# A change to a kernel

A Trainium2 kernel in raw Bass. Each change is traced through the code before it is run; then its result is given, and at the end why.

## The inputs

From the reference program:

~~~python
D_MODEL = 1024
BATCH = 1
SEQ = 2048
DEPTH = 1
D_MIX = D_MODEL
GLA_HEADS = 4
GLA_DV = 128
GLA_DK = 64
GLA_KEY = GLA_HEADS * GLA_DK
GLA_VAL = GLA_HEADS * GLA_DV
GATE_RANK = 16
GATE_TAU = 16.0
CHUNK = 64
CONV_CH = D_MIX - GLA_VAL
CONV_GROUPS = 8
CONV_W = 31
D_FF = 4 * D_MODEL
EPS = 1e-6
OFF_Q = 0
OFF_K = OFF_Q + GLA_KEY
OFF_V = OFF_K + GLA_KEY
OFF_G = OFF_V + GLA_VAL
OFF_A = OFF_G + GLA_VAL
OFF_C = OFF_A + GATE_RANK
D_IN = OFF_C + 2 * CONV_CH
kernel_name = "hybrid_gla_conformer_conv_block"
_drawn_inputs = setup_inputs
def setup_inputs(seed: int = 0) -> dict:
    key = jax.random.key(seed)
    ks = jax.random.split(key, 16)
    f32 = jnp.float32
    nrm = lambda k, shape, s: jax.random.normal(k, shape, f32) * s
    return {
        "x": jax.random.normal(ks[0], (BATCH, SEQ, D_MODEL), f32),
        "norm1_g": 1.0 + nrm(ks[1], (DEPTH, D_MODEL), 0.02),
        "w_in": nrm(ks[2], (DEPTH, D_MODEL, D_IN), D_MODEL ** -0.5),
        "w_gate_up": nrm(ks[3], (DEPTH, GATE_RANK, GLA_KEY), GATE_RANK ** -0.5),
        "b_gate": nrm(ks[4], (DEPTH, GLA_KEY), 0.1),
        "gla_norm_g": 1.0 + nrm(ks[5], (DEPTH, GLA_DV), 0.02),
        "conv_w": nrm(ks[6], (DEPTH, CONV_W, CONV_CH), CONV_W ** -0.5),
        "conv_b": nrm(ks[7], (DEPTH, CONV_CH), 0.02),
        "conv_norm_g": 1.0 + nrm(ks[8], (DEPTH, CONV_CH), 0.02),
        "conv_norm_b": nrm(ks[9], (DEPTH, CONV_CH), 0.02),
        "w_out": nrm(ks[10], (DEPTH, D_MIX, D_MODEL), D_MIX ** -0.5),
        "norm2_g": 1.0 + nrm(ks[11], (DEPTH, D_MODEL), 0.02),
        "w_mlp_in": nrm(ks[12], (DEPTH, D_MODEL, D_FF), D_MODEL ** -0.5),
        "w_mlp_out": nrm(ks[13], (DEPTH, D_FF, D_MODEL), D_FF ** -0.5),
        "final_norm_g": 1.0 + nrm(ks[14], (D_MODEL,), 0.02),
    }
def setup_inputs(seed=0):
    import zlib
    import numpy as np
    out = dict(_drawn_inputs(seed))
    spreads = {}
    factors = {'norm1_g': 2.837,
     'b_gate': 3.227,
     'gla_norm_g': 6.154,
     'conv_b': 12.181,
     'conv_norm_g': 46.253,
     'conv_norm_b': 46.171,
     'norm2_g': 9.822,
     'final_norm_g': 8.237}
    for name, (base, spread) in spreads.items():
        noise = np.random.default_rng([zlib.crc32(name.encode()), seed]).standard_normal(out[name].shape)
        drawn = base * np.exp(spread * noise) if base else spread * noise
        out[name] = __import__('jax').numpy.asarray(drawn.astype(out[name].dtype))
    for name, factor in factors.items():
        out[name] = (out[name] * factor).astype(out[name].dtype)
    return out
~~~

## The kernel

This version passes the check below. Parts that the changes do not touch are left out, as marked.

~~~python
from contextlib import ExitStack
import concourse.bass as bass
from concourse import mybir
F32 = mybir.dt.float32
F32R = mybir.dt.float32r
BF16 = mybir.dt.bfloat16
I32 = mybir.dt.int32
ALU = mybir.AluOpType
ACT = mybir.ActivationFunctionType
P = 128
D_MODEL = 1024
SEQ = 2048
HEADS = 4
DV = 128
DK = 64
KEY = HEADS * DK
VAL = HEADS * DV
RANK = 16
TAU = 16.0
CONV_CH = D_MODEL - VAL
CONV_GROUP = CONV_CH // 8
TAPS = 31
HALO = TAPS - 1
D_FF = 4 * D_MODEL
EPS = 1e-6
OFF_Q = 0
OFF_K = OFF_Q + KEY
OFF_V = OFF_K + KEY
OFF_G = OFF_V + VAL
OFF_A = OFF_G + VAL
OFF_C = OFF_A + RANK
KT = D_MODEL // P
BLK = 512
NB = SEQ // BLK
TT = BLK // P
CT = CONV_CH // P
PAIRS = HEADS // 2
LEVELS = [64, 32, 16, 8, 4, 2, 1]
NL = len(LEVELS)
NE = NL + 2
UNIT = 512
STAGES = 4
SLOTS = 4
CONV_UNITS = 2 * 2 * CT
FRONT_UNITS = CONV_UNITS + 2 * (KEY // P) * 2 + KT + 2 * HEADS
OUT_UNITS = 2 * KT
BLOCK_UNITS = FRONT_UNITS + OUT_UNITS
OUT_END = BLOCK_UNITS - CONV_UNITS
HALF = 1024
NH = SEQ // HALF
HT = HALF // P
FC = 256
FT = FC // P
NF = D_FF // FC
def three_products(nc, out, w_hi, w_lo, x_hi, x_lo, first, last):
    nc.tensor.matmul(out, w_hi, x_hi, start=first, stop=False)
    nc.tensor.matmul(out, w_hi, x_lo, start=False, stop=False)
    return nc.tensor.matmul(out, w_lo, x_hi, start=False, stop=last)
def block_steps(mix, nxt):
    before = (lambda *x: [x]) if mix else (lambda *x: [])
    unit = 0
    def take(name, arg, n):
        nonlocal unit
        unit += n
        return (name, arg, unit - n, n)
# ... lines 66 to 120 left out
    at = fill[0][2]
# ... lines 122 to 159 left out
EARLY_STEPS = 2
EARLY_TAPS = 16
ALL_TAPS = TAPS * CT
V_GLA = 13
GLA_SPAN = 8
GLA_SPAN_SHORT = 5.5
GN_UNITS = [0.5, 2, 3.6]
CN_UNITS = [2, 4, 5, 6, 7, 8, 9, 11, 13]
def mixer_block(nc, x, norm1_g, w_in, w_gate_up, b_gate, gla_norm_g, conv_w, conv_b,
                conv_norm_g, conv_norm_b, w_out, h_dram):
    with ExitStack() as ctx:
        def sb(name, shape, dt=F32):
            return ctx.enter_context(nc.sbuf_tensor(name, shape, dt))
        def sem(name):
            return ctx.enter_context(nc.semaphore(name))
# ... lines 175 to 228 left out
        acc = ctx.enter_context(nc.psum_tensor("acc", [P, 8, 512], F32))
# ... lines 230 to 278 left out
        FIRST = first_steps()
        START = block_steps(False, True)
        BODY = block_steps(True, True)
        END = block_steps(True, False)
        LAST = last_steps()
        def base(b):
            if isinstance(b, int) and b <= 0:
                return 0 if b < 0 else CONV_UNITS
            return b * BLOCK_UNITS if not (isinstance(b, int) and b == NB) else NB * BLOCK_UNITS - OUT_UNITS
        def run(eng, do):
            for s in FIRST:
                do(s, -1)
            for s in START:
                do(s, 0)
            with eng.Fori(1, NB - 1) as b:
                for s in BODY:
                    do(s, b)
            for s in END:
                do(s, NB - 1)
            for s in LAST:
                do(s, NB)
        LAST_UNIT = NB * BLOCK_UNITS
        assert all(n % STAGES == 0 for n in (CONV_UNITS, FRONT_UNITS, OUT_UNITS))
        LOWS = 2 * TT
        def first(b):
            return isinstance(b, int) and b <= 0
        def pair(step):
            return range(step[1] * 2, step[1] * 2 + 2)
# ... lines 307 to 309 left out
        h_t = h_dram.rearrange("(n p) d -> p n d", p=P)
# ... lines 311 to 323 left out
        STREAMS = [sources(steps) for steps in (FIRST, START, BODY, END, LAST)]
        assert [len(u) for u in STREAMS] == [CONV_UNITS, FRONT_UNITS, BLOCK_UNITS, OUT_END, OUT_UNITS]
        @block.sync
        def _(sp):
            def load(n, src, before):
                if before is not None:
                    sp.wait_ge(w_lo_ok, before)
                dst = w_raw[:, n % STAGES, :]
                if len(src.shape) == 3:
                    dst = dst.rearrange("p (k e) -> p k e", e=P)
                sp.dma_start(dst, src).then_inc(w_ld[n % STAGES], 16)
            def load_ahead(b, i):
                n = i + SLOTS + STAGES
# ... lines 337 to 344 left out
            def x_load(b, t):
                if not (isinstance(b, int) and b == 0 and t < 2):
                    sp.wait_ge(xt_pe, b * 2 * TT + 2 * (t - 1))
                if isinstance(b, int):
                    src = x_t[:, b * TT + t, :]
                else:
                    src = x_t[:, bass.ds(b * TT + t, 1), :].rearrange("p a d -> p (a d)")
                sp.dma_start(x_nat[:, t % 2, :], src).then_inc(x_ld[t % 2], 16)
            def tok(ap, b, half):
                if isinstance(b, int):
                    return ap[:, b * TT:b * TT + TT, half * 512:half * 512 + 512]
                return ap[:, bass.ds(b * TT, TT), half * 512:half * 512 + 512]
            def res_load(m, half):
                sp.wait_ge(h_st, (m * 2 + half + 1) * 16)
                if half == 0:
                    sp.wait_ge(x_ssq, NB * TT if isinstance(m, int) else (m + 3) * TT)
                sp.dma_start(res[:, :, :], tok(x_t, m, half)).then_inc(res_ld, 16)
            def h_store(m, half):
                sp.wait_ge(sum_ok, m * LOWS + (half + 1) * TT)
                sp.dma_start(tok(h_t, m, half), res[:, :, :]).then_inc(h_st, 16)
# ... lines 365 to 396 left out
            def mk(ins):
                n_made[0] += 1
                ins.then_inc(made, 1)
# ... lines 400 to 430 left out
            def split_lo(g, slot, stage):
                pool.wait_ge(w_hi_ok, g + 1)
                nc.gpsimd.tensor_tensor(w_lo[:, slot, :], w_raw[:, stage, :], w_hi[:, slot, :].bitcast(F32),
                                        ALU.subtract).then_inc(w_lo_ok, 1)
            def split_next(b, i):
                n = i + SLOTS
                if isinstance(b, int) and base(b) + n >= LAST_UNIT:
                    return
                split_lo(base(b) + n, n % SLOTS, n % STAGES)
# ... lines 440 to 505 left out
            def split_hi(g, slot, stage, b, n):
                act.wait_ge(w_ld[stage], (stage_round(b, n) + 1) * 16)
                if not (isinstance(g, int) and g < SLOTS):
                    act.wait_ge(w_used, g - SLOTS + 1)
                nc.scalar.activation(w_hi[:, slot, :], w_raw[:, stage, :], ACT.Copy).then_inc(w_hi_ok, 1)
            def stage_round(b, n):
                if isinstance(b, int):
                    return (base(b) + n) // STAGES
                return b * (BLOCK_UNITS // STAGES) + n // STAGES
            def split_next(b, i):
                n = i + SLOTS
                if isinstance(b, int) and base(b) + n >= LAST_UNIT:
                    return
                split_hi(base(b) + n, n % SLOTS, n % STAGES, b, n)
# ... lines 520 to 672 left out
            def carry_wait():
                nc.vector.tensor_copy(pace[:, :], one_col[:, :])
# ... lines 675 to 845 left out
            def weights(b, i):
                pe.wait_ge(w_lo_ok, base(b) + i + 1)
# ... lines 848 to 1031 left out
CONSTS = 16 * (1 + 1 + 2 + 4 + 1)
MADE = 12 + P // CONV_GROUP + 1 + 2 * NL
QK_BANK = [1, 1, 1, 0]
G_BANK = [1, 0, 1, 0]
X_BANKS = [(4, 5), (0, 1), (0, 1), (4, 5)]
OUT_BANK = [(4, 5, 0, 1), (0, 1, 4, 5)]
V_BANK = [1, 0, 4, 5]
GN_BANK = [2, 3, 6, 7]
CN_BANK = [4, 5, 4, 5]
def mlp_block(nc, h_dram, norm2_g, w_mlp_in, w_mlp_out, final_norm_g, out):
    with ExitStack() as ctx:
        def sb(name, shape, dt=F32):
            return ctx.enter_context(nc.sbuf_tensor(name, shape, dt))
        def sem(name):
            return ctx.enter_context(nc.semaphore(name))
        h_sb = sb("h_sb", [P, HT, D_MODEL])
        hn = sb("hn", [P, 2, D_MODEL])
        m_junk = sb("m_junk", [P, D_MODEL], BF16)
        g2_row = sb("g2_row", [P, D_MODEL])
        gf_row = sb("gf_row", [P, D_MODEL])
        m_ssq = sb("m_ssq", [P, HT])
        m_rstd = sb("m_rstd", [P, HT])
# ... lines 1054 to 1056 left out
        m_ident = sb("m_ident", [P, P])
        hT_hi = sb("hT_hi", [P, KT, HALF], F32R)
        hT_lo = sb("hT_lo", [P, KT, HALF], F32R)
        raw = sb("raw", [P, 2 * FT, D_MODEL])
        m_hi = sb("m_hi", [P, 2 * FT, D_MODEL], F32R)
        m_lo = sb("m_lo", [P, 2 * FT, D_MODEL], F32R)
        relu = sb("relu", [P, 2 * FT, 512])
        ff_hi = sb("ff_hi", [P, FT, HALF], F32R)
        ff_lo = sb("ff_lo", [P, FT, HALF], F32R)
        ps = ctx.enter_context(nc.psum_tensor("ps", [P, 8, 512], F32))
        rows_ld = sem("rows_ld")
        m_made = sem("m_made")
        h_ld = sem("h_ld")
        sq_ok = sem("sq_ok")
        rs_ok = sem("rs_ok")
        hn_ok = sem("hn_ok")
        m_ld = [sem(f"m_ld{i}") for i in range(2 * FT)]
        m_hi_ok = sem("m_hi_ok")
        m_lo_ok = sem("m_lo_ok")
        up_pe = sem("up_pe")
        relu_ok = sem("relu_ok")
        sqr_ok = sem("sqr_ok")
        ff_hi_ok = sem("ff_hi_ok")
        ff_lo_ok = sem("ff_lo_ok")
        down_pe = sem("down_pe")
        add_ok = sem("add_ok")
        fsq_ok = sem("fsq_ok")
        frs_ok = sem("frs_ok")
        fin_ok = sem("fin_ok")
        out_st = sem("out_st")
        block = ctx.enter_context(nc.Block())
        NG = HT * 2
        NT = HT * 2
        def up_n(half, f):
            return f * 4 + (half + 1) * NT
        def add_n(half, f):
            return f * NG + (half + 1) * NT
        h_t = h_dram.rearrange("(n p) d -> p n d", p=P)
        out_t = out.rearrange("(n p) d -> p n d", p=P)
        w1_t = w_mlp_in.rearrange("(k p) f -> p k f", p=P)
        w2_t = w_mlp_out.rearrange("(f p) d -> p f d", p=P)
        @block.sync
        def _(sp):
            sp.dma_start(g2_row[:, :], norm2_g.partition_broadcast(P)).then_inc(rows_ld, 16)
            sp.dma_start(gf_row[:, :], final_norm_g.partition_broadcast(P)).then_inc(rows_ld, 16)
            for half in range(NH):
                for t in range(HT):
                    if half > 0:
                        sp.wait_ge(out_st, (t + 1) * 16)
                    if t < 1:
                        pass
                    sp.dma_start(h_sb[:, t, :], h_t[:, half * HT + t, :]).then_inc(h_ld, 16)
                    sp.wait_ge(h_ld, (half * HT + t + 1) * 16)
                def step_weights(f):
                    for i in range(2 * FT):
                        if half > 0 or not isinstance(f, int):
                            sp.wait_ge(m_lo_ok, (f + half * NF - 1) * 2 * FT + i + 1)
                        if i < FT:
                            src = w1_t[:, :, bass.ds(f * FC + i * P, P)]
                            dst = raw[:, i, :].rearrange("p (k c) -> p k c", c=P)
                        else:
                            src = w2_t[:, bass.ds(f * FT + i - FT, 1), :].rearrange("p a d -> p (a d)")
                            dst = raw[:, i, :]
                        sp.dma_start(dst, src).then_inc(m_ld[i], 16)
                step_weights(0)
                with sp.Fori(1, NF) as f:
                    step_weights(f)
                for t in range(HT):
                    sp.wait_ge(fin_ok, half * HT + t + 1)
                    sp.dma_start(out_t[:, half * HT + t, :], h_sb[:, t, :]).then_inc(out_st, 16)
                    sp.wait_ge(out_st, (half * HT + t + 1) * 16)
        @block.gpsimd
        def _(pool):
            nc.gpsimd.memset(m_neg_half[:, :], -0.5)
            nc.gpsimd.memset(m_eps[:, :], EPS)
            nc.gpsimd.memset(m_inv_d[:, :], 1.0 / D_MODEL)
            nc.gpsimd.memset(m_ident[:, :], 0.0).then_inc(m_made, 1)
            pool.wait_ge(m_made, 1)
            nc.gpsimd.affine_select(out=m_ident[:, :], in_=m_ident[:, :], compare_op=ALU.not_equal, fill=1.0,
                                    base=0, pattern=[[-1, P]], channel_multiplier=1).then_inc(m_made, 1)
            def row_rstd(ready, done, n, t):
                pool.wait_ge(ready, n + 1)
                for i, (a, const, op) in enumerate(((m_ssq, m_inv_d, ALU.mult), (m_rstd, m_eps, ALU.add),
                                                    (m_rstd, m_neg_half, ALU.pow))):
                    if i > 0:
                        pool.wait_ge(done, 3 * n + i)
                    nc.gpsimd.tensor_tensor(m_rstd[:, t:t + 1], a[:, t:t + 1], const[:, :], op).then_inc(done, 1)
            for half in range(NH):
                for t in range(HT):
                    if half > 0:
                        pool.wait_ge(fin_ok, (half - 1) * HT + t + 1)
                    row_rstd(sq_ok, rs_ok, half * HT + t, t)
                with pool.Fori(half * NF, (half + 1) * NF) as f:
                    for i in range(2 * FT):
                        pool.wait_ge(m_hi_ok, f * 2 * FT + i + 1)
                        nc.gpsimd.tensor_tensor(m_lo[:, i, :], raw[:, i, :], m_hi[:, i, :].bitcast(F32),
                                                ALU.subtract).then_inc(m_lo_ok, 1)
                for t in range(HT):
                    pool.wait_ge(hn_ok, half * HT + t + 1)
                    row_rstd(fsq_ok, frs_ok, half * HT + t, t)
        @block.scalar
        def _(act):
            def split_hi(f, i):
                act.wait_ge(m_ld[i], (f + 1) * 16)
                nc.scalar.activation(m_hi[:, i, :], raw[:, i, :], ACT.Copy).then_inc(m_hi_ok, 1)
            def ff(half, f, i):
                act.wait_ge(up_pe, up_n(half, f) + i + 1)
                if i == 0:
                    act.wait_ge(add_ok, add_n(half, f))
                nc.scalar.activation(relu[:, i, :], ps[:, i, :], ACT.Relu).then_inc(relu_ok, 1)
            def ff_high(f, i):
                t, q = i // 2, i % 2
                act.wait_ge(sqr_ok, f * 4 + i + 1)
                nc.scalar.activation(ff_hi[:, t, q * 512:(q + 1) * 512], relu[:, i, :], ACT.Copy).then_inc(ff_hi_ok, 1)
            for half in range(NH):
                for t in range(HT):
                    n = half * HT + t
                    act.wait_ge(h_ld, (n + 1) * 16)
                    if n > 0:
                        act.wait_ge(sq_ok, n)
                    if half > 0:
                        act.wait_ge(fsq_ok, half * HT)
                        act.wait_ge(frs_ok, half * HT * 3)
                    nc.scalar.activation(m_junk[:, :], h_sb[:, t, :], ACT.Square,
                                         accum_out=m_ssq[:, t:t + 1]).then_inc(sq_ok, 1)
                    for g in range(2):
                        act.wait_ge(up_pe, half * NF * 4 + 2 * n + g + 1)
                        nc.scalar.activation(hT_hi[:, g * 4:g * 4 + 4, t * P:(t + 1) * P],
                                             ps[:, (2 * n + g) % 8, :].rearrange("p (k c) -> p k c", c=P),
                                             ACT.Copy).then_inc(relu_ok, 1)
                with act.Fori(half * NF, (half + 1) * NF) as f:
                    for i in range(FT):
                        act.wait_ge(up_pe, up_n(half, f))
                        split_hi(f, i)
                    act.wait_ge(add_ok, add_n(half, f))
                    for i in range(FT, 2 * FT):
                        split_hi(f, i)
                    for i in range(4):
                        ff(half, f, i)
                        ff_high(f, i)
                for t in range(HT):
                    n = half * HT + t
                    act.wait_ge(add_ok, add_n(half, (half + 1) * NF))
                    act.wait_ge(sq_ok, (half + 1) * HT)
                    act.wait_ge(rs_ok, (half + 1) * HT * 3)
                    if n > 0:
                        act.wait_ge(fsq_ok, n)
                    nc.scalar.activation(m_junk[:, :], h_sb[:, t, :], ACT.Square,
                                         accum_out=m_ssq[:, t:t + 1]).then_inc(fsq_ok, 1)
        @block.vector
        def _(dve):
            dve.wait_ge(rows_ld, 32)
            for half in range(NH):
                for t in range(HT):
                    n = half * HT + t
                    dve.wait_ge(rs_ok, 3 * (n + 1))
                    if n >= 2:
                        dve.wait_ge(up_pe, half * NF * 4 + 2 * (n - 1))
                    nc.vector.scalar_tensor_tensor(out=hn[:, t % 2, :], in0=h_sb[:, t, :], scalar=m_rstd[:, t:t + 1],
                                                   in1=g2_row[:, :], op0=ALU.mult, op1=ALU.mult).then_inc(hn_ok, 1)
                    for g in range(2):
                        dve.wait_ge(relu_ok, half * NF * 4 + 2 * n + g + 1)
                        at = (slice(None), slice(g * 4, g * 4 + 4), slice(t * P, (t + 1) * P))
                        nc.vector.tensor_tensor(hT_lo[at], ps[:, (2 * n + g) % 8, :].rearrange("p (k c) -> p k c", c=P),
                                                hT_hi[at].bitcast(F32), ALU.subtract).then_inc(add_ok, 1)
                with dve.Fori(half * NF, (half + 1) * NF) as f:
                    for i in range(4):
                        t, q = i // 2, i % 2
                        dve.wait_ge(relu_ok, up_n(half, f) + i + 1)
                        nc.vector.tensor_tensor(relu[:, i, :], relu[:, i, :], relu[:, i, :], ALU.mult).then_inc(sqr_ok, 1)
                        dve.wait_ge(ff_hi_ok, f * 4 + i + 1)
                        c = slice(q * 512, (q + 1) * 512)
                        nc.vector.tensor_tensor(ff_lo[:, t, c], relu[:, i, :], ff_hi[:, t, c].bitcast(F32),
                                                ALU.subtract).then_inc(ff_lo_ok, 1)
                    for n in range(NG):
                        t, c = n // 2, slice(n % 2 * 512, n % 2 * 512 + 512)
                        dve.wait_ge(down_pe, f * NG + n + 1)
                        nc.vector.tensor_tensor(h_sb[:, t, c], ps[:, 4 + n % 4, :], h_sb[:, t, c],
                                                ALU.add).then_inc(add_ok, 1)
                for t in range(HT):
                    n = half * HT + t
                    dve.wait_ge(frs_ok, 3 * (n + 1))
                    nc.vector.scalar_tensor_tensor(out=h_sb[:, t, :], in0=h_sb[:, t, :], scalar=m_rstd[:, t:t + 1],
                                                   in1=gf_row[:, :], op0=ALU.mult, op1=ALU.mult).then_inc(fin_ok, 1)
        @block.tensor
        def _(pe):
            pe.wait_ge(m_made, 2)
            for half in range(NH):
                for t in range(HT):
                    n = half * HT + t
                    pe.wait_ge(hn_ok, n + 1)
                    for g in range(2):
                        i = 2 * n + g
                        if half > 0 and t < 4:
                            pe.wait_ge(add_ok, add_n(half - 1, half * NF))
                        elif t >= 4:
                            pe.wait_ge(add_ok, half * NF * NG + i - 7)
                        for k in range(4):
                            kk = g * 4 + k
                            ins = nc.tensor.transpose(ps[:, i % 8, k * P:(k + 1) * P], hn[:, t % 2, kk * P:(kk + 1) * P],
                                                      m_ident[:, :])
                        ins.then_inc(up_pe, 1)
                pe.wait_ge(add_ok, add_n(half, half * NF))
                with pe.Fori(half * NF, (half + 1) * NF) as f:
                    for i in range(4):
                        t, q = i // 2, i % 2
                        if q == 0:
                            pe.wait_ge(m_lo_ok, f * 2 * FT + t + 1)
                        pe.wait_ge(relu_ok, up_n(half, f))
                        for k in range(KT):
                            c = slice(k * P, (k + 1) * P)
                            ins = three_products(nc, ps[:, i, :], m_hi[:, t, c], m_lo[:, t, c],
                                                 hT_hi[:, k, q * 512:(q + 1) * 512], hT_lo[:, k, q * 512:(q + 1) * 512],
                                                 k == 0, k == KT - 1)
                        ins.then_inc(up_pe, 1)
                    pe.wait_ge(m_lo_ok, (f + 1) * 2 * FT)
                    for n in range(NG):
                        t, q = n // 2, n % 2
                        c = slice(q * 512, (q + 1) * 512)
                        r = slice(t * P, (t + 1) * P)
                        if n == 0:
                            pe.wait_ge(ff_lo_ok, f * 4 + 3)
                        if n == NG // 2:
                            pe.wait_ge(ff_lo_ok, f * 4 + 4)
                        pe.wait_ge(add_ok, add_n(half, f) + max(n - 3, 0))
                        for i in range(FT):
                            o = ps[:, 4 + n % 4, :]
                            nc.tensor.matmul(o, ff_hi[:, i, r], m_hi[:, FT + i, c], start=(i == 0), stop=False)
                            nc.tensor.matmul(o, ff_hi[:, i, r], m_lo[:, FT + i, c], start=False, stop=False)
                            ins = nc.tensor.matmul(o, ff_lo[:, i, r], m_hi[:, FT + i, c], start=False, stop=(i == FT - 1))
                        ins.then_inc(down_pe, 1)
def hybrid_block(nc, x, norm1_g, w_in, w_gate_up, b_gate, gla_norm_g, conv_w, conv_b, conv_norm_g,
                 conv_norm_b, w_out, norm2_g, w_mlp_in, w_mlp_out, final_norm_g, out):
    h_dram = nc.dram_tensor("h_dram", [SEQ, D_MODEL], F32).ap()
    mixer_block(nc, x, norm1_g, w_in, w_gate_up, b_gate, gla_norm_g, conv_w, conv_b, conv_norm_g,
                conv_norm_b, w_out, h_dram)
    mlp_block(nc, h_dram, norm2_g, w_mlp_in, w_mlp_out, final_norm_g, out)
_INS = ["x", "norm1_g", "w_in", "w_gate_up", "b_gate", "gla_norm_g", "conv_w", "conv_b", "conv_norm_g",
        "conv_norm_b", "w_out", "norm2_g", "w_mlp_in", "w_mlp_out", "final_norm_g"]
_PER_CHANNEL = ["b_gate", "gla_norm_g", "conv_w", "conv_b", "conv_norm_g", "conv_norm_b"]
def kernel(**inputs):
# ... lines 1298 to 1302 left out
    for name in _INS:
# ... lines 1304 to 1310 left out
        args.append(nc.dram_tensor(f"in_{name}", a.shape, mybir.dt.from_np(a.dtype), kind="ExternalInput").ap())
    out = nc.dram_tensor("out_h", [SEQ, D_MODEL], F32, kind="ExternalOutput").ap()
# ... lines 1313 to 1316 left out
~~~

## The check

Each version is built for the chip and then run in the instruction-level simulator with its race detector on. The run must end, and the outputs must be finite and agree with the reference within bounds. A version can fail by a data race, a semaphore race, a deadlock, NaN or inf, wrong values, a read of memory that it has not written, or a refusal by the build. The simulator fills memory that was never written with NaN and refuses most reads of bytes that still belong to an earlier tile.

## Change 1, to the kernel above

~~~diff
--- before.py
+++ after.py
@@ -51,6 +51,7 @@
 HT = HALF // P
 FC = 256
 FT = FC // P
+HN = 4
 NF = D_FF // FC
 def three_products(nc, out, w_hi, w_lo, x_hi, x_lo, first, last):
     nc.tensor.matmul(out, w_hi, x_hi, start=first, stop=False)
@@ -160,7 +161,7 @@
 EARLY_STEPS = 2
 EARLY_TAPS = 16
 ALL_TAPS = TAPS * CT
-V_GLA = 13
+V_GLA = 16
 GLA_SPAN = 8
 GLA_SPAN_SHORT = 5.5
 GN_UNITS = [0.5, 2, 3.6]
@@ -1045,12 +1046,12 @@
         def sem(name):
             return ctx.enter_context(nc.semaphore(name))
         h_sb = sb("h_sb", [P, HT, D_MODEL])
-        hn = sb("hn", [P, 2, D_MODEL])
+        hn = sb("hn", [P, HN, D_MODEL])
         m_junk = sb("m_junk", [P, D_MODEL], BF16)
         g2_row = sb("g2_row", [P, D_MODEL])
         gf_row = sb("gf_row", [P, D_MODEL])
-        m_ssq = sb("m_ssq", [P, HT])
-        m_rstd = sb("m_rstd", [P, HT])
+        m_ssq = sb("m_ssq", [P, 2 * NH * HT])
+        m_rstd = sb("m_rstd", [P, 2 * NH * HT])
         m_neg_half = sb("m_neg_half", [P, 1])
         m_eps = sb("m_eps", [P, 1])
         m_inv_d = sb("m_inv_d", [P, 1])
@@ -1064,13 +1065,19 @@
         ff_hi = sb("ff_hi", [P, FT, HALF], F32R)
         ff_lo = sb("ff_lo", [P, FT, HALF], F32R)
         ps = ctx.enter_context(nc.psum_tensor("ps", [P, 8, 512], F32))
-        rows_ld = sem("rows_ld")
+        g2_ld = sem("g2_ld")
+        gf_ld = sem("gf_ld")
         m_made = sem("m_made")
-        h_ld = sem("h_ld")
+        hn_ld = [sem(f"hn_ld{i}") for i in range(HN)]
+        h_ld = [sem(f"h_ld{i}") for i in range(HT)]
+        out_st = [sem(f"out_st{i}") for i in range(HT)]
+        m_ld = [sem(f"m_ld{i}") for i in range(2 * FT)]
         sq_ok = sem("sq_ok")
         rs_ok = sem("rs_ok")
         hn_ok = sem("hn_ok")
-        m_ld = [sem(f"m_ld{i}") for i in range(2 * FT)]
+        tr_pe = sem("tr_pe")
+        tr_hi_ok = sem("tr_hi_ok")
+        tr_lo_ok = sem("tr_lo_ok")
         m_hi_ok = sem("m_hi_ok")
         m_lo_ok = sem("m_lo_ok")
         up_pe = sem("up_pe")
@@ -1080,51 +1087,77 @@
         ff_lo_ok = sem("ff_lo_ok")
         down_pe = sem("down_pe")
         add_ok = sem("add_ok")
-        fsq_ok = sem("fsq_ok")
-        frs_ok = sem("frs_ok")
         fin_ok = sem("fin_ok")
-        out_st = sem("out_st")
         block = ctx.enter_context(nc.Block())
         NG = HT * 2
-        NT = HT * 2
-        def up_n(half, f):
-            return f * 4 + (half + 1) * NT
-        def add_n(half, f):
-            return f * NG + (half + 1) * NT
+        UP = 2 * FT
+        def run(eng, begin, step):
+            begin()
+            for half in range(NH):
+                step(half * NF)
+                with eng.Fori(half * NF + 1, (half + 1) * NF - 1) as f:
+                    step(f)
+                step((half + 1) * NF - 1)
+        def wait(eng, sem_, count):
+            if not (isinstance(count, int) and count <= 0):
+                eng.wait_ge(sem_, count)
+        def is_step(f, n):
+            return isinstance(f, int) and f == n
         h_t = h_dram.rearrange("(n p) d -> p n d", p=P)
         out_t = out.rearrange("(n p) d -> p n d", p=P)
         w1_t = w_mlp_in.rearrange("(k p) f -> p k f", p=P)
         w2_t = w_mlp_out.rearrange("(f p) d -> p f d", p=P)
         @block.sync
         def _(sp):
-            sp.dma_start(g2_row[:, :], norm2_g.partition_broadcast(P)).then_inc(rows_ld, 16)
-            sp.dma_start(gf_row[:, :], final_norm_g.partition_broadcast(P)).then_inc(rows_ld, 16)
+            def hn_load(n):
+                if n >= HN:
+                    sp.wait_ge(tr_pe, 2 * (n - HN + 1))
+                sp.dma_start(hn[:, n % HN, :], h_t[:, n, :]).then_inc(hn_ld[n % HN], 16)
+            def h_load(half, t):
+                if half > 0:
+                    sp.wait_ge(out_st[t], half * 16)
+                sp.dma_start(h_sb[:, t, :], h_t[:, half * HT + t, :]).then_inc(h_ld[t], 16)
+            def out_store(half, t):
+                sp.wait_ge(fin_ok, half * HT + t + 1)
+                sp.dma_start(out_t[:, half * HT + t, :], h_sb[:, t, :]).then_inc(out_st[t], 16)
+            def weights(f, g):
+                for i in range(2 * FT):
+                    wait(sp, m_lo_ok, (f - 1) * 2 * FT + i + 1)
+                    if i < FT:
+                        src = w1_t[:, :, bass.ds(g * FC + i * P, P)]
+                        dst = raw[:, i, :].rearrange("p (k c) -> p k c", c=P)
+                    else:
+                        src = w2_t[:, bass.ds(g * FT + i - FT, 1), :].rearrange("p a d -> p (a d)")
+                        dst = raw[:, i, :]
+                    sp.dma_start(dst, src).then_inc(m_ld[i], 16)
+            sp.dma_start(hn[:, 0, :], h_t[:, 0, :]).then_inc(hn_ld[0], 16)
+            sp.dma_start(g2_row[:, :], norm2_g.partition_broadcast(P)).then_inc(g2_ld, 16)
+            for n in range(1, HN):
+                hn_load(n)
+            weights(0, 0)
+            for n in range(HN, HT):
+                hn_load(n)
+            for t in range(HT):
+                h_load(0, t)
+            sp.dma_start(gf_row[:, :], final_norm_g.partition_broadcast(P)).then_inc(gf_ld, 16)
             for half in range(NH):
-                for t in range(HT):
-                    if half > 0:
-                        sp.wait_ge(out_st, (t + 1) * 16)
-                    if t < 1:
-                        pass
-                    sp.dma_start(h_sb[:, t, :], h_t[:, half * HT + t, :]).then_inc(h_ld, 16)
-                    sp.wait_ge(h_ld, (half * HT + t + 1) * 16)
-                def step_weights(f):
-                    for i in range(2 * FT):
-                        if half > 0 or not isinstance(f, int):
-                            sp.wait_ge(m_lo_ok, (f + half * NF - 1) * 2 * FT + i + 1)
-                        if i < FT:
-                            src = w1_t[:, :, bass.ds(f * FC + i * P, P)]
-                            dst = raw[:, i, :].rearrange("p (k c) -> p k c", c=P)
-                        else:
-                            src = w2_t[:, bass.ds(f * FT + i - FT, 1), :].rearrange("p a d -> p (a d)")
-                            dst = raw[:, i, :]
-                        sp.dma_start(dst, src).then_inc(m_ld[i], 16)
-                step_weights(0)
-                with sp.Fori(1, NF) as f:
-                    step_weights(f)
-                for t in range(HT):
-                    sp.wait_ge(fin_ok, half * HT + t + 1)
-                    sp.dma_start(out_t[:, half * HT + t, :], h_sb[:, t, :]).then_inc(out_st, 16)
-                    sp.wait_ge(out_st, (half * HT + t + 1) * 16)
+                if half > 0:
+                    for t in range(HT):
+                        out_store(half - 1, t)
+                    for t in range(HT):
+                        h_load(half, t)
+                with sp.Fori(1, NF) as g:
+                    weights(g + half * NF, g)
+                if half + 1 < NH:
+                    for n in range((half + 1) * HT, (half + 1) * HT + HN):
+                        hn_load(n)
+                    weights((half + 1) * NF, 0)
+                    for n in range((half + 1) * HT + HN, (half + 2) * HT):
+                        hn_load(n)
+            for t in range(HT):
+                out_store(NH - 1, t)
+            for t in range(HT):
+                sp.wait_ge(out_st[t], NH * 16)
         @block.gpsimd
         def _(pool):
             nc.gpsimd.memset(m_neg_half[:, :], -0.5)
@@ -1134,157 +1167,210 @@
             pool.wait_ge(m_made, 1)
             nc.gpsimd.affine_select(out=m_ident[:, :], in_=m_ident[:, :], compare_op=ALU.not_equal, fill=1.0,
                                     base=0, pattern=[[-1, P]], channel_multiplier=1).then_inc(m_made, 1)
-            def row_rstd(ready, done, n, t):
-                pool.wait_ge(ready, n + 1)
+            def row_rstd(n):
+                pool.wait_ge(sq_ok, n + 1)
                 for i, (a, const, op) in enumerate(((m_ssq, m_inv_d, ALU.mult), (m_rstd, m_eps, ALU.add),
                                                     (m_rstd, m_neg_half, ALU.pow))):
                     if i > 0:
-                        pool.wait_ge(done, 3 * n + i)
-                    nc.gpsimd.tensor_tensor(m_rstd[:, t:t + 1], a[:, t:t + 1], const[:, :], op).then_inc(done, 1)
-            for half in range(NH):
-                for t in range(HT):
-                    if half > 0:
-                        pool.wait_ge(fin_ok, (half - 1) * HT + t + 1)
-                    row_rstd(sq_ok, rs_ok, half * HT + t, t)
-                with pool.Fori(half * NF, (half + 1) * NF) as f:
-                    for i in range(2 * FT):
-                        pool.wait_ge(m_hi_ok, f * 2 * FT + i + 1)
-                        nc.gpsimd.tensor_tensor(m_lo[:, i, :], raw[:, i, :], m_hi[:, i, :].bitcast(F32),
-                                                ALU.subtract).then_inc(m_lo_ok, 1)
-                for t in range(HT):
-                    pool.wait_ge(hn_ok, half * HT + t + 1)
-                    row_rstd(fsq_ok, frs_ok, half * HT + t, t)
+                        pool.wait_ge(rs_ok, 3 * n + i)
+                    nc.gpsimd.tensor_tensor(m_rstd[:, n:n + 1], a[:, n:n + 1], const[:, :], op).then_inc(rs_ok, 1)
+            def low(f, i):
+                pool.wait_ge(m_hi_ok, f * 2 * FT + i + 1)
+                nc.gpsimd.tensor_tensor(m_lo[:, i, :], raw[:, i, :], m_hi[:, i, :].bitcast(F32),
+                                        ALU.subtract).then_inc(m_lo_ok, 1)
+            def step(f):
+                for i in range(2 * FT):
+                    if not (is_step(f, NF) and i < FT):
+                        low(f, i)
+                if is_step(f, NF - 1):
+                    for n in range(HT, 2 * HT):
+                        row_rstd(n)
+                    for i in range(FT):
+                        low(NF, i)
+                if is_step(f, NF) or is_step(f, 2 * NF - 1):
+                    for t in range(HT):
+                        row_rstd((2 if f == NF else 3) * HT + t)
+            def begin():
+                for n in range(HT):
+                    row_rstd(n)
+            run(pool, begin, step)
         @block.scalar
         def _(act):
+            def square(n):
+                act.wait_ge(hn_ld[n % HN], (n // HN + 1) * 16)
+                wait(act, sq_ok, n)
+                nc.scalar.activation(m_junk[:, :], hn[:, n % HN, :], ACT.Square,
+                                     accum_out=m_ssq[:, n:n + 1]).then_inc(sq_ok, 1)
+            def transposed_hi(n):
+                half, t = divmod(n, HT)
+                for g in range(2):
+                    i = 2 * n + g
+                    act.wait_ge(tr_pe, i + 1)
+                    nc.scalar.activation(hT_hi[:, g * 4:g * 4 + 4, t * P:(t + 1) * P],
+                                         ps[:, i % 4, :].rearrange("p (k c) -> p k c", c=P),
+                                         ACT.Copy).then_inc(tr_hi_ok, 1)
+            def last_square(half, t):
+                n = (half + 2) * HT + t
+                act.wait_ge(add_ok, ((half + 1) * NF - 1) * NG + 2 * t + 2)
+                act.wait_ge(sq_ok, n)
+                nc.scalar.activation(m_junk[:, :], h_sb[:, t, :], ACT.Square,
+                                     accum_out=m_ssq[:, n:n + 1]).then_inc(sq_ok, 1)
             def split_hi(f, i):
                 act.wait_ge(m_ld[i], (f + 1) * 16)
+                if i < FT:
+                    wait(act, up_pe, f * UP)
+                else:
+                    wait(act, down_pe, f * NG)
                 nc.scalar.activation(m_hi[:, i, :], raw[:, i, :], ACT.Copy).then_inc(m_hi_ok, 1)
-            def ff(half, f, i):
-                act.wait_ge(up_pe, up_n(half, f) + i + 1)
+            def ff(f, i):
+                act.wait_ge(up_pe, f * UP + i + 1)
                 if i == 0:
-                    act.wait_ge(add_ok, add_n(half, f))
+                    wait(act, ff_lo_ok, f * UP)
                 nc.scalar.activation(relu[:, i, :], ps[:, i, :], ACT.Relu).then_inc(relu_ok, 1)
-            def ff_high(f, i):
                 t, q = i // 2, i % 2
-                act.wait_ge(sqr_ok, f * 4 + i + 1)
+                act.wait_ge(sqr_ok, f * UP + i + 1)
                 nc.scalar.activation(ff_hi[:, t, q * 512:(q + 1) * 512], relu[:, i, :], ACT.Copy).then_inc(ff_hi_ok, 1)
-            for half in range(NH):
-                for t in range(HT):
-                    n = half * HT + t
-                    act.wait_ge(h_ld, (n + 1) * 16)
-                    if n > 0:
-                        act.wait_ge(sq_ok, n)
-                    if half > 0:
-                        act.wait_ge(fsq_ok, half * HT)
-                        act.wait_ge(frs_ok, half * HT * 3)
-                    nc.scalar.activation(m_junk[:, :], h_sb[:, t, :], ACT.Square,
-                                         accum_out=m_ssq[:, t:t + 1]).then_inc(sq_ok, 1)
-                    for g in range(2):
-                        act.wait_ge(up_pe, half * NF * 4 + 2 * n + g + 1)
-                        nc.scalar.activation(hT_hi[:, g * 4:g * 4 + 4, t * P:(t + 1) * P],
-                                             ps[:, (2 * n + g) % 8, :].rearrange("p (k c) -> p k c", c=P),
-                                             ACT.Copy).then_inc(relu_ok, 1)
-                with act.Fori(half * NF, (half + 1) * NF) as f:
+            def step(f):
+                for i in range(2 * FT):
+                    if not (is_step(f, NF) and i < FT):
+                        split_hi(f, i)
+                for i in range(UP):
+                    if is_step(f, NF - 1):
+                        square(HT + 2 * i)
+                        square(HT + 2 * i + 1)
+                    if is_step(f, NF):
+                        last_square(0, 2 * i)
+                        last_square(0, 2 * i + 1)
+                    ff(f, i)
+                if is_step(f, NF - 1):
                     for i in range(FT):
-                        act.wait_ge(up_pe, up_n(half, f))
-                        split_hi(f, i)
-                    act.wait_ge(add_ok, add_n(half, f))
-                    for i in range(FT, 2 * FT):
-                        split_hi(f, i)
-                    for i in range(4):
-                        ff(half, f, i)
-                        ff_high(f, i)
-                for t in range(HT):
-                    n = half * HT + t
-                    act.wait_ge(add_ok, add_n(half, (half + 1) * NF))
-                    act.wait_ge(sq_ok, (half + 1) * HT)
-                    act.wait_ge(rs_ok, (half + 1) * HT * 3)
-                    if n > 0:
-                        act.wait_ge(fsq_ok, n)
-                    nc.scalar.activation(m_junk[:, :], h_sb[:, t, :], ACT.Square,
-                                         accum_out=m_ssq[:, t:t + 1]).then_inc(fsq_ok, 1)
+                        split_hi(NF, i)
+                    for n in range(HT, 2 * HT):
+                        transposed_hi(n)
+                if is_step(f, 2 * NF - 1):
+                    for t in range(HT):
+                        last_square(1, t)
+            def begin():
+                for t in range(HT + 1):
+                    if t < HT:
+                        square(t)
+                    if t > 0:
+                        transposed_hi(t - 1)
+            run(act, begin, step)
         @block.vector
         def _(dve):
-            dve.wait_ge(rows_ld, 32)
-            for half in range(NH):
-                for t in range(HT):
-                    n = half * HT + t
-                    dve.wait_ge(rs_ok, 3 * (n + 1))
-                    if n >= 2:
-                        dve.wait_ge(up_pe, half * NF * 4 + 2 * (n - 1))
-                    nc.vector.scalar_tensor_tensor(out=hn[:, t % 2, :], in0=h_sb[:, t, :], scalar=m_rstd[:, t:t + 1],
-                                                   in1=g2_row[:, :], op0=ALU.mult, op1=ALU.mult).then_inc(hn_ok, 1)
-                    for g in range(2):
-                        dve.wait_ge(relu_ok, half * NF * 4 + 2 * n + g + 1)
-                        at = (slice(None), slice(g * 4, g * 4 + 4), slice(t * P, (t + 1) * P))
-                        nc.vector.tensor_tensor(hT_lo[at], ps[:, (2 * n + g) % 8, :].rearrange("p (k c) -> p k c", c=P),
-                                                hT_hi[at].bitcast(F32), ALU.subtract).then_inc(add_ok, 1)
-                with dve.Fori(half * NF, (half + 1) * NF) as f:
-                    for i in range(4):
-                        t, q = i // 2, i % 2
-                        dve.wait_ge(relu_ok, up_n(half, f) + i + 1)
-                        nc.vector.tensor_tensor(relu[:, i, :], relu[:, i, :], relu[:, i, :], ALU.mult).then_inc(sqr_ok, 1)
-                        dve.wait_ge(ff_hi_ok, f * 4 + i + 1)
-                        c = slice(q * 512, (q + 1) * 512)
-                        nc.vector.tensor_tensor(ff_lo[:, t, c], relu[:, i, :], ff_hi[:, t, c].bitcast(F32),
-                                                ALU.subtract).then_inc(ff_lo_ok, 1)
-                    for n in range(NG):
-                        t, c = n // 2, slice(n % 2 * 512, n % 2 * 512 + 512)
-                        dve.wait_ge(down_pe, f * NG + n + 1)
-                        nc.vector.tensor_tensor(h_sb[:, t, c], ps[:, 4 + n % 4, :], h_sb[:, t, c],
-                                                ALU.add).then_inc(add_ok, 1)
-                for t in range(HT):
-                    n = half * HT + t
-                    dve.wait_ge(frs_ok, 3 * (n + 1))
-                    nc.vector.scalar_tensor_tensor(out=h_sb[:, t, :], in0=h_sb[:, t, :], scalar=m_rstd[:, t:t + 1],
-                                                   in1=gf_row[:, :], op0=ALU.mult, op1=ALU.mult).then_inc(fin_ok, 1)
+            def normalise(n):
+                dve.wait_ge(rs_ok, 3 * (n + 1))
+                nc.vector.scalar_tensor_tensor(out=hn[:, n % HN, :], in0=hn[:, n % HN, :], scalar=m_rstd[:, n:n + 1],
+                                               in1=g2_row[:, :], op0=ALU.mult, op1=ALU.mult).then_inc(hn_ok, 1)
+            def transposed_lo(n):
+                half, t = divmod(n, HT)
+                for g in range(2):
+                    i = 2 * n + g
+                    dve.wait_ge(tr_hi_ok, i + 1)
+                    at = (slice(None), slice(g * 4, g * 4 + 4), slice(t * P, (t + 1) * P))
+                    nc.vector.tensor_tensor(hT_lo[at], ps[:, i % 4, :].rearrange("p (k c) -> p k c", c=P),
+                                            hT_hi[at].bitcast(F32), ALU.subtract).then_inc(tr_lo_ok, 1)
+            def last_norm(half, t):
+                n = (half + 2) * HT + t
+                dve.wait_ge(rs_ok, 3 * (n + 1))
+                nc.vector.scalar_tensor_tensor(out=h_sb[:, t, :], in0=h_sb[:, t, :], scalar=m_rstd[:, n:n + 1],
+                                               in1=gf_row[:, :], op0=ALU.mult, op1=ALU.mult).then_inc(fin_ok, 1)
+            def step(f):
+                for i in range(UP):
+                    if is_step(f, NF):
+                        last_norm(0, 2 * i)
+                        last_norm(0, 2 * i + 1)
+                    dve.wait_ge(relu_ok, f * UP + i + 1)
+                    nc.vector.tensor_tensor(relu[:, i, :], relu[:, i, :], relu[:, i, :], ALU.mult).then_inc(sqr_ok, 1)
+                    dve.wait_ge(ff_hi_ok, f * UP + i + 1)
+                    t, c = i // 2, slice(i % 2 * 512, i % 2 * 512 + 512)
+                    nc.vector.tensor_tensor(ff_lo[:, t, c], relu[:, i, :], ff_hi[:, t, c].bitcast(F32),
+                                            ALU.subtract).then_inc(ff_lo_ok, 1)
+                if is_step(f, NF - 1):
+                    for n in range(HT, HT + 2):
+                        normalise(n)
+                for n in range(NG):
+                    t, c = n // 2, slice(n % 2 * 512, n % 2 * 512 + 512)
+                    if n % 2 == 0 and isinstance(f, int) and f % NF == 0:
+                        dve.wait_ge(h_ld[t], (f // NF + 1) * 16)
+                    dve.wait_ge(down_pe, f * NG + n + 1)
+                    nc.vector.tensor_tensor(h_sb[:, t, c], ps[:, 4 + n % 4, :], h_sb[:, t, c],
+                                            ALU.add).then_inc(add_ok, 1)
+                    if n % 2 == 1 and is_step(f, NF - 1):
+                        transposed_lo(HT + t)
+                        if t + 2 < HT:
+                            normalise(HT + t + 2)
+                    if n % 2 == 1 and is_step(f, 2 * NF - 1) and t > 1:
+                        last_norm(1, t - 2)
+                if is_step(f, 2 * NF - 1):
+                    last_norm(1, HT - 2)
+                    last_norm(1, HT - 1)
+            def begin():
+                dve.wait_ge(g2_ld, 16)
+                for t in range(HT + 1):
+                    if t < HT:
+                        normalise(t)
+                    if t > 0:
+                        transposed_lo(t - 1)
+                dve.wait_ge(gf_ld, 16)
+            run(dve, begin, step)
         @block.tensor
         def _(pe):
-            pe.wait_ge(m_made, 2)
-            for half in range(NH):
-                for t in range(HT):
-                    n = half * HT + t
-                    pe.wait_ge(hn_ok, n + 1)
-                    for g in range(2):
-                        i = 2 * n + g
-                        if half > 0 and t < 4:
-                            pe.wait_ge(add_ok, add_n(half - 1, half * NF))
-                        elif t >= 4:
-                            pe.wait_ge(add_ok, half * NF * NG + i - 7)
-                        for k in range(4):
-                            kk = g * 4 + k
-                            ins = nc.tensor.transpose(ps[:, i % 8, k * P:(k + 1) * P], hn[:, t % 2, kk * P:(kk + 1) * P],
-                                                      m_ident[:, :])
-                        ins.then_inc(up_pe, 1)
-                pe.wait_ge(add_ok, add_n(half, half * NF))
-                with pe.Fori(half * NF, (half + 1) * NF) as f:
-                    for i in range(4):
-                        t, q = i // 2, i % 2
-                        if q == 0:
-                            pe.wait_ge(m_lo_ok, f * 2 * FT + t + 1)
-                        pe.wait_ge(relu_ok, up_n(half, f))
-                        for k in range(KT):
-                            c = slice(k * P, (k + 1) * P)
-                            ins = three_products(nc, ps[:, i, :], m_hi[:, t, c], m_lo[:, t, c],
-                                                 hT_hi[:, k, q * 512:(q + 1) * 512], hT_lo[:, k, q * 512:(q + 1) * 512],
-                                                 k == 0, k == KT - 1)
-                        ins.then_inc(up_pe, 1)
-                    pe.wait_ge(m_lo_ok, (f + 1) * 2 * FT)
-                    for n in range(NG):
-                        t, q = n // 2, n % 2
-                        c = slice(q * 512, (q + 1) * 512)
-                        r = slice(t * P, (t + 1) * P)
-                        if n == 0:
-                            pe.wait_ge(ff_lo_ok, f * 4 + 3)
-                        if n == NG // 2:
-                            pe.wait_ge(ff_lo_ok, f * 4 + 4)
-                        pe.wait_ge(add_ok, add_n(half, f) + max(n - 3, 0))
-                        for i in range(FT):
-                            o = ps[:, 4 + n % 4, :]
-                            nc.tensor.matmul(o, ff_hi[:, i, r], m_hi[:, FT + i, c], start=(i == 0), stop=False)
-                            nc.tensor.matmul(o, ff_hi[:, i, r], m_lo[:, FT + i, c], start=False, stop=False)
-                            ins = nc.tensor.matmul(o, ff_lo[:, i, r], m_hi[:, FT + i, c], start=False, stop=(i == FT - 1))
-                        ins.then_inc(down_pe, 1)
+            def transpose(n):
+                pe.wait_ge(hn_ok, n + 1)
+                for g in range(2):
+                    i = 2 * n + g
+                    if HT <= n < HT + 2:
+                        pe.wait_ge(relu_ok, NF * UP)
+                    elif i >= 4:
+                        pe.wait_ge(tr_lo_ok, i - 3)
+                    for k in range(4):
+                        kk = g * 4 + k
+                        ins = nc.tensor.transpose(ps[:, i % 4, k * P:(k + 1) * P], hn[:, n % HN, kk * P:(kk + 1) * P],
+                                                  m_ident[:, :])
+                    ins.then_inc(tr_pe, 1)
+            def up(f, i):
+                t, q = i // 2, i % 2
+                if q == 0:
+                    pe.wait_ge(m_lo_ok, f * 2 * FT + t + 1)
+                wait(pe, relu_ok, (f - 1) * UP + i + 1)
+                for k in range(KT):
+                    c = slice(k * P, (k + 1) * P)
+                    ins = three_products(nc, ps[:, i, :], m_hi[:, t, c], m_lo[:, t, c],
+                                         hT_hi[:, k, q * 512:(q + 1) * 512], hT_lo[:, k, q * 512:(q + 1) * 512],
+                                         k == 0, k == KT - 1)
+                ins.then_inc(up_pe, 1)
+            def down(f, n):
+                t, q = n // 2, n % 2
+                c = slice(q * 512, (q + 1) * 512)
+                r = slice(t * P, (t + 1) * P)
+                if n == 0:
+                    pe.wait_ge(ff_lo_ok, f * UP + 3)
+                if n == NG // 2:
+                    pe.wait_ge(ff_lo_ok, f * UP + 4)
+                wait(pe, add_ok, f * NG + n - 3)
+                for i in range(FT):
+                    o = ps[:, 4 + n % 4, :]
+                    nc.tensor.matmul(o, ff_hi[:, i, r], m_hi[:, FT + i, c], start=(i == 0), stop=False)
+                    nc.tensor.matmul(o, ff_hi[:, i, r], m_lo[:, FT + i, c], start=False, stop=False)
+                    ins = nc.tensor.matmul(o, ff_lo[:, i, r], m_hi[:, FT + i, c], start=False, stop=(i == FT - 1))
+                ins.then_inc(down_pe, 1)
+            def step(f):
+                if isinstance(f, int) and f % NF == 0:
+                    pe.wait_ge(tr_lo_ok, (f // NF + 1) * 2 * HT)
+                for i in range(UP):
+                    up(f, i)
+                pe.wait_ge(m_lo_ok, (f + 1) * 2 * FT)
+                for n in range(NG):
+                    down(f, n)
+                    if n % 2 == 1 and is_step(f, NF - 1):
+                        transpose(HT + n // 2)
+            def begin():
+                pe.wait_ge(m_made, 2)
+                for n in range(HT):
+                    transpose(n)
+            run(pe, begin, step)
 def hybrid_block(nc, x, norm1_g, w_in, w_gate_up, b_gate, gla_norm_g, conv_w, conv_b, conv_norm_g,
                  conv_norm_b, w_out, norm2_g, w_mlp_in, w_mlp_out, final_norm_g, out):
     h_dram = nc.dram_tensor("h_dram", [SEQ, D_MODEL], F32).ap()
~~~

### Trace

1. Hunks in order.
   - `HN = 4` is new. `V_GLA` goes 13 to 16 in the mixer.
   - `hn` goes from 2 to 4 slots. `m_ssq` and `m_rstd` go from 8 to 32 columns.
   - Semaphores: `rows_ld` splits into `g2_ld` and `gf_ld`. `h_ld` and `out_st` become one per tile, and `hn_ld` is one per slot. `tr_pe`, `tr_hi_ok`, `tr_lo_ok` are new. `fsq_ok` and `frs_ok` go.
   - Helpers `run`, `wait`, `is_step` peel the first and last step of each half.
   - Sync: raw tiles go into `hn`, `h_sb` is loaded separately, and stores of half 0 move after the weights of step NF.
   - Pool: `row_rstd(n)` over 32 columns; work of the half boundary is folded into steps NF-1 and NF.
   - Scalar: `square` of half 1 and `last_square` of half 0 are interleaved with `ff`.
   - Vector: `normalise` in place in `hn`, with `transposed_lo` and `last_norm` inside steps.
   - Tensor: transposes use banks 0 to 3 (`i % 4`); those of half 1 sit inside the down loop of step NF-1.

2. Constants: HT = 8, NH = 2, FC = 256, FT = 2, NF = 16, UP = 4, NG = 16. The users of `V_GLA` are in lines left out, so its effect cannot be traced.

3. Space per partition in KiB: `h_sb` 32, `hn` 16, `m_junk` 2, two rows 8, `m_ident` 0.5, `hT_hi` and `hT_lo` 64, `raw`, `m_hi`, `m_lo` 48, `relu` 8, `ff_hi` and `ff_lo` 16. That is 194.5 plus a few hundred bytes, about 13 below the roughly 208 usable. Semaphores number 43, under the 256 on the core, of which some are reserved.

4. Start of the block. Does `begin` run through? Sync loads hn 0 to 3 without slot waits (`if n >= HN`). Scalar does `square(0)`, Pool `row_rstd(0)` reaches rs_ok 3, Vector `normalise(0)` waits 3 and `g2_ld` 16, and Tensor transposes 0 into banks 0 and 1, giving tr_pe 2. Load 4 waits `tr_pe` 2*(4-4+1) = 2 and refills slot 0. Scalar's order is square(1), transposed_hi(0), ..., square(4), transposed_hi(3). Square(4)'s load needs only transpose(0), which needs no transposed tile to be evacuated. Transpose(2), i = 4, waits tr_lo_ok 1, set after transposed_hi(0), which precedes square(2) on Scalar. Load 7 needs transpose(3), i = 6 and 7, hence tr_lo_ok 4, from transposed_hi(1), ahead of square(7). No cycle here.

5. Is `hn_ld[0]` ambiguous when load 4 shares it with load 0? Load 4 is issued only after tr_pe 2, which follows square(0), which already took its wait of 16. Each load of a slot is separated this way, so the counts are unambiguous.

6. First step, f = 0. `wait` drops counts at or below 0. Tensor waits `tr_lo_ok` 16, so banks 0 to 3 are evacuated before `up(0,0)`. Vector waits `h_ld[t]` 16 before its first add into `h_sb[:, t]`. Banks 4 to 7 are reused behind `add_ok` f*NG + n - 3.

7. Middle step, f = 5. `up(5,0)` waits relu_ok 17, so bank 0's previous contents were read. `split_hi(5,0)` waits up_pe 20 before overwriting `m_hi[:,0]`; `split_hi(5,2)` waits down_pe 80, which on Scalar's queue also precedes the new `ff_hi` writes. `relu` is rewritten after ff_lo_ok 20. Weight load f waits m_lo_ok 4*(f-1)+i+1, freeing `raw`. The steady loop holds.

8. Last step of half 0, f = 15. Here `is_step(f, NF - 1)` puts new waits into Scalar's `ff` loop:
   - i = 0: square(8), square(9), ff(15,0)
   - i = 1: square(10), square(11), ff(15,1)
   - i = 2: square(12), square(13), ff(15,2)
   - i = 3: square(14), square(15), ff(15,3)

   Can all these squares get their tiles with four slots?

9. Tiles 8 to 11. Sync issues `hn_load(n)` for range(8, 12) with waits tr_pe 10, 12, 14, 16. `begin` issued 8 tiles of transposes with two increments each, so tr_pe stands at 16. All four loads go, and squares 8 to 11 complete. Next `weights(16, 0)` waits m_lo_ok 61 to 64, which Pool reaches in step 15 from `low(15, i)` without depending on `ff`. Sync therefore gets on to `hn_load(12)`.

10. Tile 12. `hn_load(12)` waits `tr_pe` at 2*(12-4+1) = 18, so transpose(8) must be complete; that is right for slot 0, which holds tile 8. Where is transpose(8) issued? In Tensor's `step(15)`, after `down(15, 1)`: `if n % 2 == 1 and is_step(f, NF - 1): transpose(HT + n // 2)`. No other place emits tiles of half 1.

11. What precedes it on Tensor? `down(15, 0)` executes `pe.wait_ge(ff_lo_ok, f * UP + 3)` = 63. The count before step 15 is 60, so Vector must finish its low part for i = 0, 1 and 2. The i = 2 one needs `relu_ok` 63, which is the Relu of ff(15,2) on Scalar.

12. And ff(15,2) stands behind square(12) on Scalar, whose wait is `act.wait_ge(hn_ld[0], (12 // 4 + 1) * 16)` = 64. That count needs loads 0, 4, 8 and 12. The chain closes: square(12) needs load 12; load 12 needs transpose(8); transpose(8) follows down(15,0); that needs ff_lo_ok 63; that needs ff(15,2); and that follows square(12). The Trainium skill's page on PSUM says the Scalar and Vector queues are strict FIFO, so the later Relu cannot pass the waiting square; a wait in an engine's stream holds what follows it.

13. Could an off-by-one open it? With relu_ok at 62, ff_lo_ok stops at 62, short of 63 by one. Sync also stands at hn_load(12), with tr_pe at 16 against 18. No other engine increments `tr_pe`, `hn_ld` or `ff_lo_ok`. Vector waits at relu_ok 63, before its `normalise(8)`, and so also withholds hn_ok 9. The stall holds for every timing.

14. Remaining places. `transposed_hi(8)` follows all ff of step 15, so up_pe has reached 64 before `hT_hi` is overwritten. At step 16 Tensor waits tr_lo_ok 32 before reusing banks 0 to 3. Output stores wait `fin_ok`, and reloads wait `out_st[t]` 16. These would be sound, but the run does not get to them.

15. Weighing. Nothing before step 15 in the traced block shows a race or an unwritten read; the unseen use of `V_GLA` in the mixer is the only open item ahead of it. The cycle among Scalar, Sync, Tensor and Vector at f = 15 is certain on every schedule. The forecast is a deadlock.

Verdict before the run: it deadlocks (chance of passing: 3 in 100).

### Result

The version deadlocked.

~~~text
DeadlockException: Deadlock detected!
simulate(): machine quiescent with 29 timeline(s) still parked — deadlock:
  core 0 I-10030: parked on SemWait { wait: SyncWait { sync_type: semaphore, id: 201, ant_name: Some("relu_ok"), wait_mode: sem_ge_imm, wait_value: Some(63), wait_reg: None }, receive_overhead_ns: 7 }
  core 0 I-11041: parked on SemWait { wait: SyncWait { sync_type: semaphore, id: 204, ant_name: Some("ff_lo_ok"), wait_mode: sem_ge_imm, wait_value: Some(63), wait_reg: None }, receive_overhead_ns: 12 }
  core 0 I-9038: parked on SemWait { wait: SyncWait { sync_type: semaphore, id: 195, ant_name: Some("tr_pe"), wait_mode: sem_ge_imm, wait_value: Some(18), wait_reg: None }, receive_overhead_ns: 0 }
[cut]
~~~

## Trying a fix

Steps 10 to 13 found it: Vector is parked on relu_ok 63, Tensor on ff_lo_ok 63 and Sync on tr_pe 18. Scalar's hn_ld[0] 64 falls in the cut part. Squares 12 to 15 must follow step 15's ff work and the transposes freeing their slots.

~~~diff
--- before.py
+++ after.py
@@ -1237,6 +1237,5 @@
                 for i in range(UP):
                     if is_step(f, NF - 1):
-                        square(HT + 2 * i)
-                        square(HT + 2 * i + 1)
+                        square(HT + i)
                     if is_step(f, NF):
                         last_square(0, 2 * i)
@@ -1248,4 +1247,6 @@
                     for n in range(HT, 2 * HT):
                         transposed_hi(n)
+                        if n + HN < 2 * HT:
+                            square(n + HN)
                 if is_step(f, 2 * NF - 1):
                     for t in range(HT):
~~~

Squares 8 to 11 need only tr_pe 16, so every ff of step 15 completes. Square(12) then follows transposed_hi(8), whose tr_pe 18 also releases load 12; Vector needs its statistic only after transposed_lo(10). Squares stay in order for sq_ok, and low(16, i) still comes after them on Pool. No memory is added. The risk is a fault hidden in steps 16 to 31, where the traced counts look sound; a pass is likely. Chance of passing: 88 in 100.

The patched version passed the check.

The pass shows that with squares 12 to 15 behind step 15's Relus the cycle is gone; the patched version was not run on a chip. The patch cures the fault. It gives up only the placing of squares 12 to 15 among step 15's `ff` work, which four slots could not allow. Scalar's own wait is not in the printed part of the message; it follows from the code and the three printed waits. Neither hunk was tested alone.

## Why change 1 failed

The rule comes from the code's waits plus the Trainium skill's statement that the Scalar and Vector queues are strict FIFO: a wait must not stand ahead of the work that leads to its own increment. Before the change each half's first squares read their own `h_sb` tiles ahead of its `Fori` and its last squares came after it, so no square waited for work that stood behind it on Scalar. A chip would hang as well (not run): no timing supplies the missing increments.

The trace in hindsight. The forecast was right, and by the true cause. Steps 9 to 12 decided it, and they hold. The 194.5 KiB and the 43 semaphores also recount correctly.

The first run settles that the program got through the mixer and the start of this block, so the unseen uses of `V_GLA` stopped nothing earlier. The verdict did not rest on left-out lines; step 2 marked that gap. That run did not reach the later places of step 14. The patched version ran through them and passed, which agrees with that step's claim that they would be sound.

To carry over. When loads into a ring of slots are interleaved with a step's own work, check for each tile beyond the ring's size that the event freeing its slot does not depend on work queued behind that tile's consumer on the same in-order engine.
